# A change to a kernel

A Trainium2 kernel in raw Bass. Each change is traced through the code before it is run; then its result is given, and at the end why.

## The inputs

From the reference program:

~~~python
D_MODEL = 1024
BATCH = 1
SEQ = 512
DEPTH = 2
CHUNK = 64
Q_BLOCK = 128
NORM_EPS = 1e-5
NEG_INF = -1e30
MAX_POS_OFFSET = 4096
MLA_HEADS = 6
MLA_NOPE = 64
MLA_ROPE = 32
MLA_V = 64
MLA_Q_RANK = 256
MLA_KV_RANK = 128
MLA_WIDTH = MLA_HEADS * MLA_V
ROPE_THETA = 10000.0
SSM_GROUPS = 24
SSM_CH = 16
SSM_STATE = 64
SSM_WIDTH = SSM_GROUPS * SSM_CH
STEP_MIN = 1e-3
STEP_MAX = 1e-1
SB_HEADS = 4
SB_DIM = 64
SB_WIDTH = SB_HEADS * SB_DIM
MIX_WIDTH = MLA_WIDTH + SSM_WIDTH + SB_WIDTH
IN_WIDTHS = (MLA_Q_RANK, MLA_KV_RANK, MLA_ROPE, SSM_WIDTH, SB_WIDTH, SB_WIDTH, SB_WIDTH)
IN_WIDTH = MLA_Q_RANK + MLA_KV_RANK + MLA_ROPE + SSM_WIDTH + 3 * SB_WIDTH
MEM_LEN = 256
MEM_HEADS = 4
MEM_HEAD_DIM = D_MODEL // MEM_HEADS
PEER_HEADS = 8
PEER_N_KEYS = 128
PEER_EXPERTS = PEER_N_KEYS * PEER_N_KEYS
PEER_TOPK = 16
PEER_KEY_DIM = 128
PEER_BLOCK = 128
DN_ALPHA = (2 * DEPTH) ** 0.25
DN_BETA = (8 * DEPTH) ** -0.25
kernel_name = 'hybrid_mla_s5_stickbreak_peer_deepnorm'
~~~

The reference program's inputs, by name, type and shape:

~~~text
x: float32 [1, 512, 1024]
mem: float32 [1, 256, 1024]
positions: int32 [1, 512]
w_in: float32 [2, 1024, 1568]
g_cq: float32 [2, 256]
g_ckv: float32 [2, 128]
w_uq: float32 [2, 256, 576]
w_ukv: float32 [2, 128, 768]
ssm_lam_re: float32 [2, 24, 64]
ssm_lam_im: float32 [2, 24, 64]
ssm_log_step: float32 [2, 24]
ssm_b_re: float32 [2, 24, 64, 16]
ssm_b_im: float32 [2, 24, 64, 16]
ssm_c_re: float32 [2, 24, 16, 64]
ssm_c_im: float32 [2, 24, 16, 64]
ssm_d: float32 [2, 24, 16]
w_glu: float32 [2, 384, 384]
b_glu: float32 [2, 384]
g_mix: float32 [2, 1024]
w_out: float32 [2, 1024, 1024]
ln_mix_g: float32 [2, 1024]
ln_mix_b: float32 [2, 1024]
w_mq: float32 [2, 1024, 1024]
w_mkv: float32 [2, 1024, 2048]
w_mo: float32 [2, 1024, 1024]
ln_mem_g: float32 [2, 1024]
ln_mem_b: float32 [2, 1024]
w_pq: float32 [2, 1024, 2048]
peer_sub_keys: float32 [2, 8, 2, 128, 128]
peer_u: float32 [2, 16384, 1024]
peer_v: float32 [2, 16384, 1024]
ln_ffn_g: float32 [2, 1024]
ln_ffn_b: float32 [2, 1024]
~~~

## The kernel

This version passes the check below. Parts that the changes do not touch are left out, as marked.

~~~python
import math
from contextlib import ExitStack
import numpy as np
from concourse import bass, mybir
F32 = mybir.dt.float32
F16 = mybir.dt.float16
I32 = mybir.dt.int32
U32 = mybir.dt.uint32
ACT = mybir.ActivationFunctionType
ALU = mybir.AluOpType
AX = mybir.AxisListType
P = 128
D, SEQ, DEPTH = 1024, 512, 2
KT, NT = D // P, SEQ // P
# ... lines 15 to 18 left out
BH, BD = 4, 64
# ... lines 20 to 66 left out
def split_high(m, act, r, k, slot=None, used=None):
# ... lines 68 to 70 left out
    m.nc.scalar.activation(m.wh[:, slot, :], m.wf[:, k, :], ACT.Copy, scale=WS).then_inc(m.high_done, 1)
# ... lines 72 to 81 left out
def project(m, out, slot, xh, xl, n, order=range(KT), part=slice(0, KT), ready=None):
    wh, wl = (w[:, slot, :].rearrange("p (k c) -> p k c", k=KT) for w in (m.wh, m.wl))
    for i, k in enumerate(order[part]):
# ... lines 85 to 90 left out
def project_rows(m, outs, slot, xh, xl):
    wh, wl = (w[:, slot, :].rearrange("p (k c) -> p k c", k=KT) for w in (m.wh, m.wl))
    for b, out in enumerate(outs):
# ... lines 94 to 127 left out
def ln_act_sd(m, act, n, bank_var):
# ... lines 129 to 131 left out
    m.nc.scalar.activation(m.rs[:, 1, :], m.rs[:, 0, :], ACT.Exp, scale=-0.5).then_inc(n.sd, 1)
# ... lines 133 to 228 left out
def half_act_sd(m, act, n, bank_var, h):
# ... lines 230 to 233 left out
    m.nc.scalar.activation(m.rs[:, 1, half(h)], m.rs[:, 0, half(h)], ACT.Exp, scale=-0.5).then_inc(n.sd, 1)
# ... lines 235 to 317 left out
def setup(nc, m, a):
    x = a.x.rearrange("(k p) t -> p k t", p=P)
    with nc.Block() as block:
# ... lines 321 to 330 left out
        def _(pool):
            nc.gpsimd.memset(m.ones[:, :], 1.0)
            nc.gpsimd.memset(m.full[:, :], -1.0)
            nc.gpsimd.memset(m.rows[:, 0:1], 0.0)
            nc.gpsimd.memset(m.rows[:, 1:2], float(EB * PK))
# ... lines 336 to 344 left out
            for out, src, op, base, step_, cm, fill in (
                    (m.ident, m.ones, ALU.is_equal, 0, -1, 1, 0.0),
                    (m.tri, m.full, ALU.is_ge, 0, -1, 1, 0.0),
# ... lines 348 to 361 left out
        def _(act):
            for f in range(KT):
                act.wait_ge(m.s_x[f * X_PIECES // KT], 16)
                nc.scalar.activation(m.xh[:, f, :], m.xT[:, f, :], ACT.Copy, scale=XS).then_inc(m.yh_done, 1)
# ... lines 366 to 373 left out
    TT, OP = nc.vector.tensor_tensor, ALU
# ... lines 375 to 383 left out
    TT, OP = nc.vector.tensor_tensor, ALU
# ... lines 385 to 404 left out
    TT, OP = nc.vector.tensor_tensor, ALU
# ... lines 406 to 416 left out
    TT, OP = nc.vector.tensor_tensor, ALU
# ... lines 418 to 427 left out
    TT, OP = nc.vector.tensor_tensor, ALU
# ... lines 429 to 448 left out
def sb_cols(a):
    return {0: 0, 1: 512, 3: 896, 2: 1024}[a], SEQ - P * a
# ... lines 451 to 460 left out
SB_W = 1280
SB_STEPS = 5
SB_PARTS = (slice(0, 512), slice(512, SB_W))
SB_IN = ((0,), (1, 3, 2))
def mixer(nc, m, a, layer):
# ... lines 466 to 471 left out
    qsb, ksb, vsb = w.take([2, SEQ]), w.take([2, SEQ]), w.take([NT, BH * BD])
    qh, kh, vm = w.take([MH, SEQ]), w.take([MH, SEQ]), w.take([NT, MH * MV])
# ... lines 474 to 479 left out
    both = w.take([3, SEQ])
# ... lines 481 to 489 left out
    sp_, later, wt = w.take([SB_W]), w.take([SB_W]), w.take([SB_W])
# ... lines 491 to 494 left out
    w.at = share + 3 * SB_W
# ... lines 496 to 512 left out
    nmx, rsum, rinv = small.take([2]), small.take([MH * NT]), small.take([MH * NT])
    half_glu = small.take([3])
    y = [qh[:, 2 * j, :] for j in range(3)] + [u[:, j, :] for j in range(3)] + [qsb[:, j, :] for j in range(2)]
    B = [m.ps[:, b, :] for b in range(8)]
    TT, STT, TS = nc.vector.tensor_tensor, nc.vector.scalar_tensor_tensor, nc.vector.tensor_scalar
    MM = nc.tensor.matmul
    EVAC = N_IN + 10
    def in_bank(n):
        return B[n % 2 if n < BH else 0]
# ... lines 522 to 533 left out
    def head_rows(x, h):
        return x.rearrange("p (b z v) -> p b z v", b=NT, z=2)[:, :, h % 2, :]
# ... lines 536 to 549 left out
    dest = [cq[:, 0, :], cq[:, 1, :], ckv[:, 0, :], kr[:, 0, :], kr[:, 1, :], u[:, 0, :], u[:, 1, :],
            u[:, 2, :], qsb[:, 0, :], qsb[:, 1, :], ksb[:, 0, :], ksb[:, 1, :]]
    iters = [(h, b) for h in range(MH) for b in range(NT)]
    def sync(sp):
# ... lines 554 to 556 left out
        for n in range(RING, T_MQ):
            load_tile(m, sp, a.proj[layer, n], n // RING, n % RING)
            if n == RING + 1:
# ... lines 560 to 564 left out
                for z, dst in enumerate((qh, kh)):
# ... lines 566 to 572 left out
            if n == T_U + 15:
                sp.wait_ge(m.moved_out, 16 * GROUPS)
                sp.wait_ge(m.prepared, 2)
# ... lines 576 to 580 left out
            if n == N_IN + 2 * RING - 1:
                for j in range(GROUPS):
                    sp.wait_ge(m.ssm_y, j + 1)
# ... lines 584 to 589 left out
    def tensor(pe):
        pe.sem_inc(m.tile_used, RING)
        def sb_scores(h):
            rows = slice(64 * (h % 2), 64 * (h % 2) + 64)
            for s in range(NT):
                o, n = sb_cols(s)
                last = MM(m.zb[:, o:o + n], ksb[rows, h // 2, s * P:(s + 1) * P],
                          qsb[rows, h // 2, s * P:], start=True, stop=True)
            return last
        for n in range(N_IN):
# ... lines 600 to 602 left out
            if n == T_VSB:
                sb_scores(0).then_inc(m.sb_z, 1)
            if n < T_VSB:
                last = project(m, B[n % 2], n % RING, m.xh, m.xl, SEQ)
            else:
                last = project_rows(m, [B[n % 2][:, b * P:(b + 1) * P] for b in range(NT)], n % RING,
                                    m.xh, m.xl)
            last.then_inc(m.tile_used, 1)
            if n == T_KRS + 1:
                pe.wait_ge(m.lat_sq, 2)
                for c in range(2):
                    MM(B[2], m.ones[:, :], rt[:, c, :], start=(c == 0), stop=(c == 1))
                pe.wait_ge(m.lat_sq, 3)
                MM(B[3], m.ones[:, :], rt[:, 2, :], start=True, stop=True).then_inc(m.lat_sum, 1)
        pe.wait_ge(m.weights, 16 * N_SMALL)
        pe.wait_ge(m.lat_done, 3)
        def turn_powers(t):
            if t == 0:
                pe.wait_ge(m.prepared, 1)
# ... lines 622 to 627 left out
        for i in range(3):
            pe.wait_ge(m.evac, N_IN + i - 1)
            for c in range(2):
                last = MM(B[(N_IN + i) % 2], uq[:, c, i * P:(i + 1) * P], cq[:, c, :],
# ... lines 632 to 635 left out
        for i in range(3):
            pe.wait_ge(m.evac, N_IN + 3 + i - 1)
            MM(B[(N_IN + 3 + i) % 2], ukv[:, i * P:(i + 1) * P], ckv[:, 0, :], start=True, stop=True)\
                .then_inc(m.up, 1)
            turn_powers(3 + i)
        for b in range(NT):
            pe.wait_ge(m.evac, N_IN + 6 + b - 1)
            MM(B[(N_IN + 6 + b) % 2][:, 0:MH * MV], ckv[:, 0, b * P:(b + 1) * P], ukv[:, MH * NOPE:],
               start=True, stop=True).then_inc(m.up, 1)
        pe.wait_ge(m.prepared, 3)
        pe.wait_ge(m.in_out, 6)
        for st in range(ST):
            j, q = st // 4, st % 4
            out = B[7][32 * q:32 * q + 32, j * P:(j + 1) * P]
            for part, weights in ((slice(0, 32), cz), (slice(32, P), cc)):
                for z in range(2):
                    rhs = weights[:, z, st, :] if part.start == 0 else \
                        weights[:, z, st, 0:STRIDE - 1, :].rearrange("p o c -> p (o c)")
                    last = MM(out[:, part], bs[:, z, st, :], rhs, start=(z == 0), stop=(z == 1))
        last.then_inc(m.in_turned, 1)
        def turned_queries(r):
            if r:
                pe.wait_ge(m.rot_done, r)
            for s in range(2):
                o = MH * NOPE + (2 * s + r) * 96
                for c in range(2):
                    last = MM(B[2 + s][0:96, :], uq[:, c, o:o + 96], cq[:, c, :], start=(c == 0), stop=(c == 1))
# ... lines 663 to 665 left out
        def ssm_in(n):
            if n == 0:
                pe.wait_ge(m.moved_back, 16 * STRIDE * GROUPS)
            if n >= 2:
                pe.wait_ge(m.ssm_mul, n - 1 if n <= BH else n)
            for i in range(2):
                for z in range(2):
                    st = 2 * n + i
                    last = MM(cols(in_bank(n), 2 * z + i), in_weights(z, st), inputs_of(st), start=True, stop=True)
            last.then_inc(m.ssm_bu, 1)
        def ssm_out(n):
            j = n // 2
            if n == 0:
                pe.wait_ge(m.rot_done, 2)
                pe.wait_ge(m.prepared, 4)
                pe.wait_ge(m.evac, EVAC + 1)
            pe.wait_ge(m.ssm_prod, n + 1)
            if n % 2 == 0 and j >= 2:
                pe.wait_ge(m.ssm_y, j - 1)
            for i in range(2):
                st = 2 * n + i
                out = cols(B[2 + j % 2], st % 4)
                MM(out, direct(st), inputs_of(st), start=True, stop=False)
                for z in range(2):
                    state = hh[:, n % 2, z, i * NS:(i + 1) * NS - 1]
                    last = MM(out[:, 1:NS], cc[:, z, st, :, :].rearrange("p o c -> p (o c)"), state,
                              start=False, stop=(z == 1))
            last.then_inc(m.ssm_read, 1)
        def sb_values(h):
            rows = slice(64 * (h % 2), 64 * (h % 2) + 64)
            pe.wait_ge(m.sb_wm, h + 1)
            if h == 2:
                pe.wait_ge(m.sb_y, 1)
            for s in range(NT):
                o, n = sb_cols(s)
                last = MM(B[7][rows, s * P:], vsb[:, s, h * BD:(h + 1) * BD], wt[:, o:o + n],
                          start=(s == 0), stop=(s == NT - 1))
            last.then_inc(m.sb_o, 1)
        ssm_in(0)
# ... lines 705 to 719 stand in the diff
            MM(m.zb[:, o0 + P:o0 + 2 * P], m.full[:, :], sp_[:, o1:o1 + P], start=False, stop=False)
            pe.wait_ge(m.sb_sp, SB_STEPS * h + 5)
            MM(m.zb[:, o1 + 2 * P:o1 + 3 * P], m.full[:, :], later[:, 2 * P:3 * P], start=False, stop=True)
            MM(m.zb[:, o0 + 2 * P:o0 + 4 * P], m.full[:, :], later[:, 0:2 * P], start=False, stop=True)\
                .then_inc(m.sb_t, 1)
            if h == 0:
# ... lines 726 to 732 stand in the diff
                sb_values(h)
            if h == 2:
                ssm_in(BH)
        def mla_s(i):
            h, b = iters[i]
            if i >= 3:
                pe.wait_ge(m.mla_e, i - 2)
            n = P * (b + 1)
            MM(score_bank(i)[:, 0:n], qh[:, h, b * P:n], kh[:, h, 0:n], start=True, stop=True)\
                .then_inc(m.mla_sc, 1)
        def mla_t(i):
            h, b = iters[i]
            n = turning(i)
            pe.wait_ge(m.mla_e, i + 1)
            if n >= 1:
                pe.wait_ge(m.mla_pt, n)
            for c in range(b + 1):
                last = nc.tensor.transpose(B[3][:, c * P:(c + 1) * P],
                                           prob[:, i % 2, c * P:(c + 1) * P], m.ident[:, :])
            last.then_inc(m.mla_tr, 1)
        def mla_o(i):
            h, b = iters[i]
            pe.wait_ge(m.mla_pt, turning(i) + 1)
            if i == 0:
                pe.wait_ge(m.sb_y, 2)
            if h >= 2 and b == 0:
                pe.wait_ge(m.mla_p, h - 1)
            for c in range(b + 1):
                last = MM(head_rows(values_bank(h), h)[:, b, :], probT[:, i % 2, c * P:(c + 1) * P],
                          vm[:, c, h * MV:(h + 1) * MV], start=(c == 0), stop=(c == b))
            last.then_inc(m.mla_av, 1)
        def mla_pair(j):
            n = pair_turning(j)
            pe.wait_ge(m.mla_p, 2 * j + 2)
            pe.wait_ge(m.mla_pt, n)
            for b in range(NT):
                last = nc.tensor.transpose(B[3][:, b * P:(b + 1) * P],
                                           rows_out[:, j % 2, b * P:(b + 1) * P], m.ident[:, :])
# ... lines 771 to 777 stand in the diff
        ssm_out(BH - 1)
        sb_values(BH - 1)
        def glu_product(j, c):
            if (j, c) == (0, 0):
                pe.wait_ge(m.glu_in, 16)
            if j == 0:
                pe.wait_ge(m.gelu_done, (3, 4, 6)[c])
            if (j, c) == (2, 0):
                pe.wait_ge(m.glu_sig, 7)
            last = MM(glu_bank(j), glu[:, c, j * P:(j + 1) * P], u[:, c, :], start=(c == 0), stop=(c == 2))
            if c == 2:
                last.then_inc(m.glu_mm, 1)
        def square_sum(g, f):
            pe.wait_ge(m.grp_sq, SQUARED.index(f) + 1)
            if f == 0:
                pe.wait_ge(m.mla_e, len(iters) - 2)
            tiles = ((0, 1, 2), (6, 7), SSM_TILES)[g]
            MM(B[GROUP_BANK[g]], m.ones[:, :], square_of(f), start=(f == tiles[0]), stop=(f == tiles[-1]))\
                .then_inc(m.grp_sum, 1)
        for i in range(len(iters)):
            if i + 2 < len(iters):
                mla_s(i + 2)
            if i == 1:
                ssm_out(BH)
                pe.wait_ge(m.ssm_y, 2)
            if i == PIECES:
                ssm_out(BH + 1)
# ... lines 805 to 845 left out
        pe.wait_ge(m.mla_e, len(iters))
        pe.wait_ge(m.mla_pt, turning(len(iters) - 1) + 1)
# ... lines 848 to 865 left out
                pe.wait_ge(m.ln_mix.res_added, N_OUT - 1 + t)
            else:
                pe.wait_ge(m.kv_out, t - 1)
            if t < N_MK:
                last = project(m, B[t % 2][:, 0:MEM], n % RING, mh, ml, MEM)
            else:
                last = project_rows(m, [B[t % 2][:, b * P:(b + 1) * P] for b in range(MT)], n % RING, mh, ml)
            last.then_inc(m.tile_used, 1)
        pe.wait_ge(m.mem_low, 1)
        memory_tile(0)
        ln_pe_sums(m, pe, m.ln_mix, B[2])
        memory_tile(1)
        ln_pe_var(m, pe, m.ln_mix, B[3], 0)
        memory_tile(2)
        ln_pe_var(m, pe, m.ln_mix, B[3], 1)
        memory_tile(3)
        ln_pe_var(m, pe, m.ln_mix, B[3], 2)
        ln_pe_var(m, pe, m.ln_mix, B[3], 3)
        for t in range(4, N_MK + N_MV):
            memory_tile(t)
    def scalar(act):
        AF = nc.scalar.activation
        def stick(h):
            act.wait_ge(m.sb_z, h + 1)
            if h >= 1:
# ... lines 891 to 900 stand in the diff
        for n in range(N_IN):
            act.wait_ge(m.tile_used, n + 1 + RING)
            if n < T_VSB:
                bank, out = B[n % 2], dest[n]
                if T_U <= n < T_QSB:
                    bank = bank.rearrange("p (k o) -> p o k", o=STRIDE)
                    out = out.rearrange("p (o k) -> p o k", o=STRIDE)
                AF(out, bank, ACT.Copy, scale=UNSCALE * (SB_SCALE if T_QSB <= n < T_KSB else 1.0))\
                    .then_inc(m.evac, 1)
            else:
                c = (n - T_VSB) * P
                AF(vsb[:, :, c:c + P], B[n % 2].rearrange("p (b c) -> p b c", b=NT), ACT.Copy,
                   scale=UNSCALE).then_inc(m.evac, 1)
            if n < N_IN + N_OUT - RING:
                split_high(m, act, (n + RING) // RING, n % RING)
            if n <= 2:
                act.wait_ge(m.evac, n + 1)
                AF(rt[:, n, :], dest[n], ACT.Square).then_inc(m.lat_sq, 1)
            if n == T_KRS + 2:
                act.wait_ge(m.lat_sum, 1)
                AF(m.rs[:, 0, :], B[2], ACT.Ln, scale=1.0 / QR, bias=m.eps[:, :])
                AF(m.rs[:, 1, :], B[3], ACT.Ln, scale=1.0 / KVR, bias=m.eps[:, :]).then_inc(m.lat_sd, 1)
                act.wait_ge(m.lat_sd, 1)
                AF(m.rs[:, :, :], m.rs[:, :, :], ACT.Exp, scale=-0.5).then_inc(m.lat_sd, 1)
            if n == T_KRS + 4:
                act.wait_ge(m.mem_in, 16)
                AF(mh[:, :, :], memf, ACT.Copy, scale=XS).then_inc(m.mem_high, 1)
            if n == 4:
                act.wait_ge(m.turned, 2)
                AF(m.sinT[:, :], m.sinT[:, :], ACT.Sin)
                AF(m.cosT[:, :], m.cosT[:, :], ACT.Sin).then_inc(m.turned, 1)
                act.preload_act_table_set(LOG_EXP)
            if n == 1:
                act.wait_ge(m.ssm_args, 1)
                AF(v.r, v.lrs, ACT.Exp)
                AF(v.sin, v.a0, ACT.Sin)
                AF(v.cos, v.a1, ACT.Sin).then_inc(m.ssm_trig, 1)
                act.preload_act_table_set(LOG_EXP)
            if n == T_VSB - 1:
                act.wait_ge(m.prepared, 2)
                stick(0)
        for i in range(10):
            act.wait_ge(m.up, i + 1)
            bank = B[(N_IN + i) % 2]
            if i < 6:
                for z in range(2):
                    last = AF((qh, kh)[i // 3][0:NOPE, 2 * (i % 3) + z, :], bank[64 * z:64 * z + 64, :], ACT.Copy,
                              scale=MLA_SCALE if i >= 3 else 1.0)
            else:
                if i == 6:
                    act.wait_ge(m.in_turned, 6)
# ... lines 952 to 957 stand in the diff
            for o in range(STRIDE):
                rows, n = slice(32 * o, 32 * o + 32), P - 32 * o
                AF(direct_a.rearrange("p (j q n) -> p j q n", j=2, q=4)[rows, :, q, 32 * o:], lags[:, 0:2, 0:n], ACT.Copy)
                last = AF(direct_b.rearrange("p (q n) -> p q n", q=4)[rows, q, 32 * o:], lags[:, 2, 0:n], ACT.Copy)
        last.then_inc(m.evac, 1)
# ... lines 963 to 978 stand in the diff
            AF(sig[:, j, :], u[:, j, :], ACT.Square, scale=GELU_CUBE ** 0.5).then_inc(m.glu_sig, 1)
        def glu_tanh(j):
            act.wait_ge(m.gelu_done, (1, 2, 5)[j])
            AF(sig[:, j, :], sig[:, j, :], ACT.Tanh, scale=GELU_SCALE).then_inc(m.glu_sig, 1)
        def glu_gate(j):
            act.wait_ge(m.glu_mm, j + 1)
            AF(sig[:, j, :], glu_bank(j), ACT.Tanh, scale=0.25, bias=half_glu[:, j:j + 1]).then_inc(m.glu_sig, 1)
        def square(f):
            if f == 2:
                act.wait_ge(m.grp_sum, 1)
            AF(square_of(f), y[f], ACT.Square, scale=SSM_PART if f in SSM_TILES else 1.0).then_inc(m.grp_sq, 1)
        def rms(n, k, need, width):
            act.wait_ge(m.grp_sum, need)
            AF(grs[:, k, :], B[GROUP_BANK[k]], ACT.Ln, scale=1.0 / width, bias=m.eps[:, :]).then_inc(m.grp_sd, 1)
            act.wait_ge(m.grp_sd, 2 * n + 1)
            AF(grs[:, k, :], grs[:, k, :], ACT.Exp, scale=-0.5).then_inc(m.grp_sd, 1)
        def high(i):
            f = Y_ORDER[i]
            if i == 0:
                act.wait_ge(m.tile_used, N_IN + RING)
            act.wait_ge(m.y_norm, i + 1)
            AF(*in_time(m.xh[:, f, :], y[f], f in SSM_TILES), ACT.Copy,
               scale=XS * SSM_PART if f in SSM_TILES else XS).then_inc(m.yh_done, 1)
        def mla_copy(i):
            n = P * (iters[i][1] + 1)
            act.wait_ge(m.mla_tr, turning(i) + 1)
            if i >= 2:
                act.wait_ge(m.mla_av, i - 1)
            AF(probT[:, i % 2, 0:n], B[3][:, 0:n], ACT.Copy).then_inc(m.mla_pt, 1)
        def mla_out(j):
            act.wait_ge(m.mla_tr, pair_turning(j) + 1)
            AF(y[j], B[3], ACT.Copy).then_inc(m.mla_pt, 1)
        for i, (h, b) in enumerate(iters):
# ... lines 1012 to 1014 left out
            act.wait_ge(m.mla_nm, i + 1)
            if i >= 2:
                act.wait_ge(m.mla_tr, turning(i - 2) + 1)
            AF(prob[:, i % 2, 0:n], score_bank(i)[:, 0:n], ACT.Exp,
               bias=nmx[:, i % 2:i % 2 + 1], accum_out=rsum[:, i:i + 1]).then_inc(m.mla_e, 1)
            if i == 1:
                act.wait_ge(m.sb_o, BH)
                AF(y[7], B[7], ACT.Copy).then_inc(m.sb_y, 1)
# ... lines 1023 to 1034 left out
            if i == TAN + 4:
                act.wait_ge(m.sb_y, 2)
# ... lines 1037 to 1045 left out
            if i == GATE + 4:
                rms(0, 1, 2, BH * BD)
                act.wait_ge(m.mla_pt, pair_turning(1) + 1)
# ... lines 1049 to 1063 left out
        act.wait_ge(m.mla_pt, pair_turning(2) + 1)
# ... lines 1065 to 1073 left out
        def memory_tile(t):
            n = T_KV + t
            act.wait_ge(m.tile_used, n + 1 + RING)
            if t < N_MK:
                last = AF(km[:, t, :], B[t % 2][:, 0:MEM], ACT.Copy, scale=UNSCALE)
            else:
                c = (t - N_MK) * P
                last = AF(vmem[:, :, c:c + P], B[t % 2][:, 0:MEM].rearrange("p (b c) -> p b c", b=MT), ACT.Copy,
# ... lines 1082 to 1099 left out
    def gpsimd(pool):
# ... lines 1101 to 1142 left out
        box = [P, 2, COARSE, FINE]
        t = tmp[:, 0:UW].rearrange("p (s a b) -> p s a b", s=2, a=COARSE)
        def masks(h):
            pool.wait_ge(m.sb_w, h + 1)
            for s in range(NT):
                o, _n = sb_cols(s)
                last = PT(wt[:, o:o + P], wt[:, o:o + P], m.before[:, :], ALU.mult)
            last.then_inc(m.sb_wm, 1)
        for q in range(UNITS):
            if 2 <= q:
                masks(q - 2)
            c, s = (tab[:, q % 2, z].rearrange("p (s a b) -> p s a b", s=2, a=COARSE) for z in range(2))
            if q >= 2:
                pool.wait_ge(m.ssm_prod, q - 1)
            cf, sf = (fine[:, z, 2 * q:2 * q + 2, 0:FINE].unsqueeze(2).to_broadcast(box) for z in range(2))
            cg, sg = (coarse[:, z, 2 * q:2 * q + 2, :].unsqueeze(3).to_broadcast(box) for z in range(2))
            PT(c, cg, cf, ALU.mult)
            step(PT(t, sg, sf, ALU.mult))
            step(PT(c, c, t, ALU.subtract))
            PT(s, sg, cf, ALU.mult)
            step(PT(t, cg, sf, ALU.mult))
            step(PT(s, s, t, ALU.add))
            pool.sem_inc(m.table, 1)
        ln_pool(m, pool, m.ln_mix, par)
    def vector(dve):
# ... lines 1168 to 1174 stand in the diff
                    o, _n = sb_cols(s)
                    last = TT(sp_[:, o:o + P], sp_[:, o:o + P], m.before[:, :], ALU.mult)
                last.then_inc(m.sb_sp, 1)
            dve.wait_ge(m.sb_sp, SB_STEPS * h + 4)
            (o1, _), (o2, _), (o3, _) = (sb_cols(s) for s in range(1, NT))
            step(TT(later[:, 2 * P:3 * P], sp_[:, o2 + P:o2 + 2 * P], sp_[:, o3:o3 + P], ALU.add))
            TT(later[:, 0:P], sp_[:, o1 + P:o1 + 2 * P], sp_[:, o2:o2 + P], ALU.add)
            TT(later[:, P:2 * P], sp_[:, o1 + 2 * P:o1 + 3 * P], later[:, 2 * P:3 * P], ALU.add).then_inc(m.sb_sp, 1)
        dve.sem_inc(m.split_done, 2 * RING)
        for n in range(N_IN):
            split_low(m, dve, (n + RING) // RING, n % RING)
            if n == 0:
                ssm_angles(m, dve, step, par, v)
            if n == 1:
                dve.wait_ge(m.params, 32)
                step(nc.vector.tensor_copy(ang, turns.bitcast(I32)))
                step(TS(ang, ang, m.freq[:, 0:1], None, ALU.mult))
                reduce_angle(nc, step, m.sinT[:, :], turns, ang, False)
                dve.sem_inc(m.turned, 1)
            if n == 2:
                ssm_factors(m, dve, step, par, v)
            if n == 3:
                reduce_angle(nc, step, m.cosT[:, :], turns, ang, True)
                dve.sem_inc(m.turned, 1)
            if n == 4:
                ssm_out_weights(m, dve, step, v, cz, turned_out)
            if n in (5, 6, 8):
# ... lines 1202 to 1207 left out
                if lag == STRIDE - 1:
                    dve.sem_inc(m.prepared, 1)
# ... lines 1210 to 1216 left out
            if n == T_KRS + 5:
# ... lines 1218 to 1224 left out
                dve.sem_inc(m.prepared, 1)
# ... lines 1226 to 1228 left out
            for o in {T_KRS + 7: (0, 1), T_KRS + 8: (2,), T_KRS + 9: (3,)}.get(n, ()):
                ssm_out_power(m, step, v, [cc[:, z, :, o - 1, :] if o else cz[:, z] for z in range(2)],
                              [cc[:, z, :, o, :] for z in range(2)])
                if o >= 2:
                    dve.sem_inc(m.prepared, 1)
# ... lines 1234 to 1259 left out
        def ssm_turn(n):
            if n:
                dve.wait_ge(m.ssm_prod, n)
            c, s = table_of(n)
            dve.wait_ge(m.table, n + 1)
            dve.wait_ge(m.ssm_bu, n + 1)
            bu = in_bank(n).rearrange("p (z t) -> p z t", z=2)
            TT(pr[:, 0], bu, c, ALU.mult)
            TT(pr[:, 1], bu, s, ALU.mult).then_inc(m.ssm_mul, 1)
        def ssm_mix(n):
            dve.wait_ge(m.ssm_mul, n + 1)
            TT(vv[:, 0, :], pr[:, 0, 0, :], pr[:, 1, 1, :], ALU.add)
            step(TT(vv[:, 1, :], pr[:, 0, 1, :], pr[:, 1, 0, :], ALU.subtract))
# ... lines 1273 to 1277 left out
        def ssm_back(n):
            c, s = table_of(n)
            TT(pr[:, 0], gg, c, ALU.mult)
            step(TT(pr[:, 1], gg, s, ALU.mult))
        def ssm_state(n):
            if n >= 2:
                dve.wait_ge(m.ssm_read, n - 1)
            TT(hh[:, n % 2, 0, :], pr[:, 0, 0, :], pr[:, 1, 1, :], ALU.subtract)
            TT(hh[:, n % 2, 1, :], pr[:, 1, 0, :], pr[:, 0, 1, :], ALU.add).then_inc(m.ssm_prod, 1)
        def ssm_skip(j):
            dve.wait_ge(m.ssm_read, 2 * j + 2)
            for st in range(4 * j, 4 * j + 4):
                x = inputs_of(st)
                last = STT(x, x, par[:, PAR["ssm_d"]][:, st:st + 1], cols(B[2 + j % 2], st % 4), ALU.mult, ALU.add)
            last.then_inc(m.ssm_y, 1)
        def ssm(n):
            ssm_turn(n)
            ssm_mix(n)
            ssm_scan(n, 0)
            step(ssm_scan(n, 1))
            ssm_back(n)
            ssm_state(n)
        def ssm_scans(n):
            ssm_scan(n, 0)
            step(ssm_scan(n, 1))
        def mla_max(i):
            n, k = P * (iters[i][1] + 1), i % 2
            dve.wait_ge(m.mla_sc, i + 1)
            if i >= 2:
                dve.wait_ge(m.mla_e, i - 1)
            nc.vector.reduce_max(nmx[:, k:k + 1], score_bank(i)[:, 0:n], AX.X, negate=True).then_inc(m.mla_nm, 1)
        def head_scale(h):
            dve.wait_ge(m.mla_av, NT * h + NT)
            if h >= 4:
                dve.wait_ge(m.mla_tr, pair_turning(h // 2 - 2) + 1)
            own = slice(NT * h, NT * h + NT)
# ... lines 1314 to 1329 stand in the diff
        ssm_scans(3)
        ssm_skip(0)
# ... lines 1332 to 1337 stand in the diff
        ssm_scans(4)
        mla_max(1)
        ssm_back(4)
        ssm_state(4)
        def gelu_argument(j):
            dve.wait_ge(m.glu_sig, (1, 2, 5)[j])
            STT(sig[:, j, :], sig[:, j, :], 1.0, u[:, j, :], ALU.add, ALU.mult).then_inc(m.gelu_done, 1)
        def gelu_twice(j):
            dve.wait_ge(m.glu_sig, (3, 4, 6)[j])
            STT(u[:, j, :], sig[:, j, :], 1.0, u[:, j, :], ALU.add, ALU.mult).then_inc(m.gelu_done, 1)
        def gated(j):
            dve.wait_ge(m.glu_sig, 7 + j)
            dve.wait_ge(m.glu_mm, 3)
            STT(u[:, j, :], sig[:, j, :], 1.0, u[:, j, :], ALU.add, ALU.mult).then_inc(m.gelu_done, 1)
        TS(half_glu, par[:, PAR["b_glu"]], 0.5, None, ALU.mult)
        def norm(k, need, tiles):
            dve.wait_ge(m.grp_sd, 2 * need)
            for i in tiles:
                f = Y_ORDER[i]
                STT(y[f], y[f], par[:, PAR["g_mix"]][:, f:f + 1], grs[:, k, :], ALU.mult, ALU.mult)\
                    .then_inc(m.y_norm, 1)
        def low(i):
            f = Y_ORDER[i]
            dve.wait_ge(m.yh_done, i + 1)
            low_part, value = in_time(m.xl[:, f, :], y[f], f in SSM_TILES)
            high_part, _ = in_time(m.xh[:, f, :], y[f], f in SSM_TILES)
            STT(low_part, value, XS * SSM_PART if f in SSM_TILES else XS, high_part, ALU.mult, ALU.subtract)\
                .then_inc(m.yl_done, 1)
        for i in range(len(iters)):
# ... lines 1367 to 1370 left out
            if i >= 6 and i % NT == 2:
                head_scale((i - 6) // NT)
            if i == 0:
                ssm_turn(BH + 1)
            if i == 1:
                ssm_mix(BH + 1)
            if i == 2:
                ssm_scan(BH + 1, 0)
            if i == 3:
                step(ssm_scan(BH + 1, 1))
            if i == 4:
                ssm_back(BH + 1)
            if i == 5:
                ssm_state(BH + 1)
# ... lines 1385 to 1445 left out
def memory(nc, m, a, layer):
# ... lines 1447 to 1452 left out
    MM = nc.tensor.matmul
    iters = [(h, b) for h in range(XH) for b in range(NT)]
# ... lines 1455 to 1463 left out
    def tensor(pe):
# ... lines 1465 to 1473 left out
        def scores(i):
# ... lines 1475 to 1478 left out
            for c in range(PAIR):
                last = MM(B[2 + i % 2][:, 0:MEM], q[:, PAIR * h + c, b * P:(b + 1) * P],
# ... lines 1481 to 1490 left out
        def values(h):
            pe.wait_ge(m.mem_pt, NT * (h + 1))
            for f in range(PAIR):
# ... lines 1494 to 1496 left out
                for c in range(MT):
                    last = MM(B[6 + f], vm[:, c, n * P:(n + 1) * P], probT[:, h % 2, c, :],
# ... lines 1499 to 1533 left out
        for j, f in enumerate(MO_LATE):
# ... lines 1535 to 1545 left out
    def scalar(act):
        AF = nc.scalar.activation
        def query(f):
            n = T_MQ + f
            act.wait_ge(m.tile_used, n + 1 + RING)
            AF(q[:, f, :], B[f % 2], ACT.Copy, scale=UNSCALE).then_inc(m.q_out, 1)
            split_high(m, act, (n + RING) // RING, n % RING)
        def exps(i):
# ... lines 1554 to 1556 left out
            AF(prob[:, i % 2, :], B[2 + i % 2][:, 0:MEM], ACT.Exp, scale=MEM_SCALE,
               bias=nmx[:, i % 2:i % 2 + 1], accum_out=rsum[:, i % 2:i % 2 + 1]).then_inc(m.mem_e, 1)
        def copy(i):
# ... lines 1560 to 1563 left out
            AF(probT[:, h % 2, :, b * P:(b + 1) * P],
               B[4 + i % 2][:, 0:MEM].rearrange("p (c t) -> p c t", c=MT), ACT.Copy)\
                .then_inc(m.mem_pt, 1)
        def high(h):
            for f in range(PAIR):
                n = PAIR * h + f
                act.wait_ge(m.mem_av, n + 1)
                AF(m.xh[:, n, :], B[6 + f], ACT.Copy, scale=XS).then_inc(m.mem_yh, 1)
# ... lines 1572 to 1647 left out
        def residual(f, t, bank, count, last=False):
# ... lines 1649 to 1705 left out
ST_N = NT - 1
# ... lines 1707 to 1753 left out
def experts(nc, m, a, layer):
    w = Region(m.work, m.words)
    scores = w.take([NT, PH * 2, PK])
# ... lines 1757 to 1774 left out
    v = Region(scores.rearrange("p a h n -> p (a h n)"), NT * PH * 2 * PK)
# ... lines 1776 to 1803 left out
    TT, STT, TS = nc.vector.tensor_tensor, nc.vector.scalar_tensor_tensor, nc.vector.tensor_scalar
    MM = nc.tensor.matmul
# ... lines 1806 to 1811 left out
    def sync(sp):
# ... lines 1813 to 1821 left out
        def keep(j):
            sp.wait_ge(m.tile_out, N_PQ + j + 1 + 2)
            sp.dma_start(m.hid[j], gst[j % RING]).then_inc(m.g_out[j % RING], 16)
            for tt in range(1, NT):
                c = j + SOONER - spread_slots(tt).stop
                if c in range(STORES if tt < NT - 1 else HEAD):
                    sp.wait_ge(m.staged, tt * CPT + 2)
                    store_gates(tt, c, m.gates_out if tt < NT - 1 else m.gates_head)
        for j in range(EB):
            if j >= LATER:
                keep(j - LATER)
# ... lines 1833 to 1842 left out
        for g in range(LAST_KEPT + 1):
# ... lines 1844 to 1852 left out
            for k in range(RING):
                if EB + g * RING + k - LATER < EB:
                    keep(EB + g * RING + k - LATER)
                block(g, k)
            if g % KEPT_PACE == 0:
                c = HEAD + g // KEPT_PACE
                store_gates(NT - 1, c, m.gates_kept[(c - HEAD) // KEPT])
# ... lines 1860 to 1868 left out
    def tensor(pe):
        pe.sem_inc(m.scored, 2)
        pe.sem_inc(m.spread, 2)
        def score(r, k):
# ... lines 1873 to 1875 left out
            for b in range(NT):
                last = MM(B[2 + k % 2][:, b * P:(b + 1) * P], qb[:, k % 2, b * P:(b + 1) * P],
# ... lines 1878 to 1919 left out
        for f in range(KT):
            last = nc.tensor.transpose(B[4 + f // NT][:, (f % NT) * P:(f % NT + 1) * P], m.xT[:, f, 0:P],
# ... lines 1922 to 1927 left out
        with pe.Fori(0, ST_N) as tt:
# ... lines 1929 to 1934 left out
            for z, x in enumerate((first, second, gate)):
# ... lines 1936 to 1939 left out
            with pe.Fori(0, R_CHUNK) as i:
                for k in range(RING):
                    projected_others(tt * R_TOK + i + (R_PQ + R_PICK + R_SEL + 2), k)
                    for c in range(k * CPH, (k + 1) * CPH):
# ... lines 1944 to 1946 left out
                        for t in range(TC):
                            out = B[4 + 2 * (c % 2) + t // 4][:, (t % 4) * P:(t % 4 + 1) * P]
                            MM(out, bhi[c % 2][:, :, t], ahot[c % 2][:, t // TI, :, t % TI], start=True, stop=False)
                            last = MM(out, blo[c % 2][:, :, t], ahot[c % 2][:, t // TI, :, t % TI], start=False,
# ... lines 1951 to 1955 left out
        def add_block(g, k, first=False, last=False):
            wait_tile(m, pe, g + (R_0 + R_PQ + R_U), k)
            pe.wait_ge(m.prod_done, g * RING + (k + 1))
            for f in ([2, 3, 4, 5, 6, 7, 0, 1] if first else range(KT)):
# ... lines 1960 to 1964 left out
                MM(out, m.wh[:, k, c], ph[:, k, :], start=first, stop=False)
                MM(out, m.wh[:, k, c], pl[:, k, :], start=False, stop=False)
                done = MM(out, m.wl[:, k, c], ph[:, k, :], start=False, stop=last)
# ... lines 1968 to 1981 left out
        for f in range(KT - 4):
            pe.wait_ge(m.ln_ffn.res_added, f + 1)
            MM(B[0], m.ones[:, :], m.xT[:, f, :], start=(f == 0), stop=False)
        for z, f in enumerate(FFN_PAIRS):
            pe.wait_ge(m.ln_ffn.res_added, f + 2 + z)
            last = MM(B[0], m.ones[:, :], m.rs[:, z, :], start=False, stop=(z == 1))
        last.then_inc(m.ln_ffn.sum, 1)
        ln_pe_vars(m, pe, m.ln_ffn, B[1])
    def scalar(act):
# ... lines 1991 to 1998 left out
        def keep_scores(i):
            act.wait_ge(m.scored, i + (1 + 2))
            AF(scores[:, :, i, :], B[2 + i % 2].rearrange("p (b n) -> p b n", b=NT), ACT.Copy)\
                .then_inc(m.sc_copied, 1)
        for i in range(N_PQ):
# ... lines 2004 to 2006 left out
            AF(qb[:, k % 2, :], B[4 + k if r == 0 else k % 2], ACT.Copy, scale=UNSCALE).then_inc(m.tile_out, 1)
# ... lines 2008 to 2012 left out
        AF(xtok, m.ps[:, 4:6, :].rearrange("p b t -> p (b t)"), ACT.Copy).then_inc(m.xtok_in, 1)
# ... lines 2014 to 2019 left out
        def product_high(g, k):
            act.wait_ge(m.multiplied, g * RING + (k + 1))
            AF(ph[:, k, :], gw[:, k, 0, :], ACT.Copy, scale=XS).then_inc(m.prod_high, 1)
# ... lines 2023 to 2025 left out
        for j in range(EB):
            for tt in range(NT):
                if j == pick_slot(tt) + 2:
                    act.wait_ge(m.best, tt + 1)
                    AF(gate, gate, ACT.Exp).then_inc(m.gate_e, 1)
                if tt and j == pick_slot(tt) + RING + TURN:
                    act.wait_ge(m.sel_turned, tt)
                    AF(firstT, B[2][:, 0:P], ACT.Copy).then_inc(m.sel_high, 1)
                    AF(secondT, B[2][:, P:2 * P], ACT.Copy).then_inc(m.sel_high, 1)
                    AF(ghi, B[2][:, 2 * P:3 * P], ACT.Copy, scale=GS).then_inc(m.sel_high, 1)
# ... lines 2036 to 2041 left out
            for tt in range(1, NT):
                slots = spread_slots(tt)
                if j in slots:
                    if tt > 1 and j == slots.start:
                        act.wait_ge(m.gates_out, 16 * STORES * (tt - 1))
                    for c in range(CPH):
                        n = (j - slots.start) * CPH + c
                        act.wait_ge(m.spread, (tt - 1) * CPT + n + 1 + 2)
                        AF(stage[:, :, n * TC:(n + 1) * TC],
                           m.ps[:, 4 + 2 * (n % 2):6 + 2 * (n % 2), :].rearrange("p z (t i) -> p i (z t)", i=P),
                           ACT.Copy, scale=1 / GS).then_inc(m.staged, 1)
# ... lines 2053 to 2062 left out
    def gpsimd(pool):
# ... lines 2064 to 2074 left out
        rows = a.experts.rearrange("l e p d -> (l e p) d")
        for i in range(N_SEL):
            if i >= GR:
                pool.wait_ge(m.added, i - GR + 2)
            pool.indirect_dma_start(vrow[:, i % GR, :], None, rows,
# ... lines 2080 to 2082 left out
    def vector(dve):
# ... lines 2084 to 2101 left out
        def sums(out, first_n, a0, b_n):
            rows = out.rearrange("p (a b) -> p a b", b=b_n)
            return TT(rows, first_n[0][:, a0:a0 + rows.shape[1]].unsqueeze(2).to_broadcast(list(rows.shape)),
                      first_n[1][:, 0:b_n].unsqueeze(1).to_broadcast(list(rows.shape)), ALU.add)
        def lists_of(tt):
            return lists.get(tt, (tv, ti, bv, bp))
        def choose_lists(which):
            jobs = []
            for z, (tt, hc) in enumerate(which):
# ... lines 2111 to 2113 left out
        def choose_sums(which):
            jobs = []
            for z, (tt, h) in enumerate(which):
# ... lines 2117 to 2224 left out
        TS(uidx, flat_id, m.rows[:, 0:1], None, ALU.add)
        TS(vidx, flat_id, m.rows[:, 1:2], None, ALU.add).then_inc(m.idx_ready, 1)
        for tt in range(1, NT):
# ... lines 2228 to 2239 left out
            for n, j in enumerate(spread_slots(tt), 2):
# ... lines 2241 to 2277 left out
                add_row(g * RING + k, g, k)
        split_low(m, dve, R_0 + R_PQ + 2 * R_U, 0)
        product_low(R_U - 1, RING - 1)
        for k in range(RING):
            add_row((R_U - 1) * RING + k, R_U - 1, k)
        for k in range(1, RING - 1):
            split_low(m, dve, R_0 + R_PQ + 2 * R_U, k)
        TS(m.rows[:, 0:1], m.rows[:, 0:1], float(EB * PK), None, ALU.add)
        TS(m.rows[:, 1:2], m.rows[:, 1:2], float(2 * EB * PK), None, ALU.add)
        dve.wait_ge(m.x_back, 16)
        for f in range(KT):
            if f < KT - 1:
                dve.wait_ge(m.out_done, f + 1)
            else:
                dve.wait_ge(m.tile_used, (R_0 + R_PQ + 2 * R_U) * RING + RING)
            STT(m.xT[:, f, :], B[f], UNSCALE / ALPHA, m.xT[:, f, :], ALU.mult, ALU.add).then_inc(m.ln_ffn.res_added, 1)
            if f in FFN_PAIRS:
                z = FFN_PAIRS.index(f)
                dve.wait_ge(m.ln_ffn.res_added, f + 1 + z)
                TT(m.rs[:, z, :], m.xT[:, f - 1, :], m.xT[:, f, :], ALU.add).then_inc(m.ln_ffn.res_added, 1)
        ln_params(m, dve, m.ln_ffn, par)
        split_low(m, dve, R_0 + R_PQ + 2 * R_U, RING - 1)
        step.restart()
        ln_dve(m, dve, m.ln_ffn, B[0])
    return sync, tensor, scalar, gpsimd, vector
# ... lines 2303 to 2309 stand in the diff
sc_copied best gate_e selected sel_turned sel_high hot spread
staged gates_out gates_head gw_used multiplied prod_high prod_done out_done xtok_turned xtok_in idx_ready dots dots_gelu added
x_saved x_back second_hot moved_out moved_back in_turned in_out""".split()
X_PIECES = 4
SETUP_SEMAPHORES = "s_x0 s_x1 s_x2 s_x3 s_small s_pool".split()
LATE_SEMAPHORES = "turned mo_half zeroed gates_kept0 gates_kept1 gates_kept2".split()
NORM_SEMAPHORES = "res_added sum centred sq var sd params out even even_out odd_out low".split()
def program(nc, inputs, out, depth=DEPTH):
    with ExitStack() as ctx:
        def sb(name, shape, dt=F32):
            return ctx.enter_context(nc.sbuf_tensor(name, shape, dt))
        a = Named()
        (a.x, a.mem, a.positions, a.freq, a.mask, a.par, a.proj, a.experts, a.urows, a.keys, a.uq, a.ukv, a.glu,
         a.cz, a.bs) = (inputs[n] for n in INPUTS)
        a.tiles = a.proj
        a.proj = a.tiles[0:DEPTH * N_PROJ].rearrange("(l n) p c -> l n p c", l=DEPTH)
        m = Named()
        m.nc = nc
        m.row_in = [ctx.enter_context(nc.semaphore(f"row_in{k}")) for k in range(GR)]
# ... lines 2329 to 2335 stand in the diff
         m.mem_e, m.mem_p, m.mem_tr, m.mem_pt, m.mem_av, m.mem_yh, m.mem_yl, m.keys_in, m.tile_out, m.act_step,
         m.dve_step, m.pool_step, m.scored, m.sc_copied, m.best, m.gate_e,
         m.selected, m.sel_turned, m.sel_high, m.hot, m.spread, m.staged, m.gates_out, m.gates_head,
         m.gw_used, m.multiplied, m.prod_high, m.prod_done, m.out_done, m.xtok_turned, m.xtok_in, m.idx_ready,
         m.dots, m.dots_gelu, m.added, m.x_saved, m.x_back, m.second_hot, m.moved_out, m.moved_back, m.in_turned,
         m.in_out) = sems
        m.loaded = [ctx.enter_context(nc.semaphore(f"loaded{k}")) for k in range(RING)]
        m.g_out = [ctx.enter_context(nc.semaphore(f"g_out{k}")) for k in range(RING)]
        m.gw_in = [ctx.enter_context(nc.semaphore(f"gw_in{k}")) for k in range(RING)]
        norms = []
        for name in ("mix", "mem", "ffn"):
            n = Named()
            own = [ctx.enter_context(nc.semaphore(f"ln_{name}_{x}")) for x in NORM_SEMAPHORES]
            (n.res_added, n.sum, n.centred, n.sq, n.var, n.sd, n.params, n.out, n.even, n.even_out, n.odd_out,
             n.low) = own
            n.g, n.b = PAR[f"ln_{name}_g"], PAR[f"ln_{name}_b"]
            norms.append((n, own))
        m.ln_mix, m.ln_mem, m.ln_ffn = (n for n, _ in norms)
        nums = [s.num for s in [*sems, *m.loaded, *m.g_out, *m.gw_in, *(s for _, own in norms for s in own)]]
        m.xT = sb("xT", [P, KT, SEQ])
        m.xh, m.xl = sb("xh", [P, KT, SEQ], F16), sb("xl", [P, KT, SEQ], F16)
        m.wf = sb("wf", [P, RING, D])
        m.wh, m.wl = sb("wh", [P, RING, D], F16), sb("wl", [P, RING, D], F16)
        m.sq = sb("sq", [P, 2, LN_W, SEQ])[:, :, :, :]
        m.sqf = m.sq.rearrange("p a b t -> p (a b) t")
        m.gain, m.bias = sb("gain", [P, KT]), sb("bias", [P, KT])
        m.rs = sb("rs", [P, 2, SEQ])
        m.ident, m.ones, m.full, m.tri, m.before = (
            sb(n, [P, P]) for n in ("ident", "ones", "full", "tri", "before"))
# ... lines 2365 to 2372 left out
        m.ps = ctx.enter_context(nc.psum_tensor("ps", [P, 8, SEQ], F32))
        m.zb = m.ps[:, 4:7, :].rearrange("p b t -> p (b t)")
# ... lines 2375 to 2379 left out
        m.rows = sb("rows", [P, 2])
# ... lines 2381 to 2429 left out
def layouts(i):
# ... lines 2431 to 2438 left out
    for b in range(NT):
# ... lines 2440 to 2471 left out
    for z, (b, c) in enumerate(((i["ssm_b_re"], i["ssm_c_re"]), (i["ssm_b_im"], i["ssm_c_im"]))):
# ... lines 2473 to 2490 left out
~~~

## The check

Each version is built for the chip and then run in the instruction-level simulator with its race detector on. The run must end, and the outputs must be finite and agree with the reference within bounds. A version can fail by a data race, a semaphore race, a deadlock, NaN or inf, wrong values, a read of memory that it has not written, or a refusal by the build. The simulator fills memory that was never written with NaN and refuses most reads of bytes that still belong to an earlier tile.

## Change 1, to the kernel above

~~~diff
--- before.py
+++ after.py
@@ -705,15 +705,11 @@
         for h in range(BH):
             rows = slice(64 * (h % 2), 64 * (h % 2) + 64)
             for i, part in enumerate(SB_IN):
-                pe.wait_ge(m.sb_sp, SB_STEPS * h + 2 * i + 1)
+                pe.wait_ge(m.sb_sp, SB_STEPS * h + 2 * i + 2)
+                pe.wait_ge(m.act_step, 8 * h + 7 + i)
                 for s in part:
                     o, n = sb_cols(s)
-                    MM(m.zb[:, o:o + n], ksb[rows, h // 2, s * P:(s + 1) * P], qsb[rows, h // 2, s * P:],
-                       start=(s < NT - 1), stop=False)
-                pe.wait_ge(m.sb_sp, SB_STEPS * h + 2 * i + 2)
-                for s in part:
-                    o, n = sb_cols(s)
-                    MM(m.zb[:, o:o + n], m.tri[:, :], sp_[:, o:o + n], start=False, stop=False)
+                    MM(m.zb[:, o:o + n], m.tri[:, :], sp_[:, o:o + n], start=(s < NT - 1), stop=False)
             (o0, _), (o1, _), (o2, _), (o3, _) = (sb_cols(s) for s in range(NT))
             MM(m.zb[:, o2 + P:o2 + 2 * P], m.full[:, :], sp_[:, o3:o3 + P], start=False, stop=True)
             MM(m.zb[:, o1 + P:o1 + 2 * P], m.full[:, :], sp_[:, o2:o2 + P], start=False, stop=False)
@@ -726,7 +722,7 @@
                 turned_queries(1)
             if h + 1 < BH:
                 ssm_in(h + 1)
-                pe.wait_ge(m.sb_w, h + 1)
+                pe.wait_ge(m.sb_sum, h + 1)
                 sb_scores(h + 1).then_inc(m.sb_z, 1)
                 if h:
                     ssm_out(h - 1)
@@ -771,7 +767,7 @@
             last.then_inc(m.mla_tr, 1)
         ssm_out(BH - 2)
         pe.wait_ge(m.rot_done, 2)
-        pe.wait_ge(m.sb_w, BH)
+        pe.wait_ge(m.sb_sum, BH)
         mla_s(0)
         mla_s(1)
         ssm_in(BH + 1)
@@ -891,10 +887,16 @@
                 act.wait_ge(m.sb_t, h)
             for i, c in enumerate(SB_PARTS):
                 AF(sp_[:, c], m.zb[:, c], ACT.Abs).then_inc(m.act_step, 1)
-                act.wait_ge(m.act_step, 6 * h + 3 * i + 1)
+                act.wait_ge(m.act_step, 8 * h + 3 * i + 1)
                 AF(sp_[:, c], sp_[:, c], ACT.Exp, scale=-1.0).then_inc(m.act_step, 1)
-                act.wait_ge(m.act_step, 6 * h + 3 * i + 2)
+                act.wait_ge(m.act_step, 8 * h + 3 * i + 2)
                 AF(sp_[:, c], sp_[:, c], ACT.Ln, bias=1.0).then_inc(m.act_step, 1)
+        def keep(h):
+            if h:
+                act.wait_ge(m.sb_o, h)
+            for i, c in enumerate(SB_PARTS):
+                act.wait_ge(m.sb_sp, SB_STEPS * h + 2 * i + 1)
+                AF(wt[:, c], m.zb[:, c], ACT.Copy).then_inc(m.act_step, 1)
         act.wait_ge(m.params, 32)
         AF(v.step, par[:, PAR["log_step"]], ACT.Exp).then_inc(m.ssm_exp, 1)
         act.sem_inc(m.high_done, RING)
@@ -952,6 +954,8 @@
                 last = AF(vm[:, i - 6, :], bank[:, 0:MH * MV], ACT.Copy)
             last.then_inc(m.evac, 1)
         act.wait_ge(m.in_turned, 7)
+        act.wait_ge(m.prepared, 4)
+        keep(0)
         act.wait_ge(m.zeroed, 1)
         for q in range(4):
             lags = B[7][32 * q:32 * q + 32, 0:GROUPS * P].rearrange("p (j n) -> p j n", j=GROUPS)
@@ -963,16 +967,15 @@
         for h in range(BH):
             if h:
                 stick(h)
+                keep(h)
             if h == 1:
                 act.wait_ge(m.rot_done, 2)
                 act.dma_start(glu, a.glu[layer].rearrange("p (a c) -> p a c", a=3)).then_inc(m.glu_in, 16)
             if h == 2:
                 act.wait_ge(m.sb_o, h)
                 AF(y[6], B[7], ACT.Copy).then_inc(m.sb_y, 1)
-            act.wait_ge(m.sb_t, h + 1)
-            if h >= 1:
-                act.wait_ge(m.sb_o, h)
-            AF(wt[:, :], m.zb[:, 0:SB_W], ACT.Exp).then_inc(m.sb_w, 1)
+            act.wait_ge(m.sb_sum, h + 1)
+            AF(wt[:, :], wt[:, :], ACT.Exp).then_inc(m.sb_w, 1)
         def glu_square(j):
             act.wait_ge(m.ssm_y, GROUPS)
             act.wait_ge(m.moved_back, 16 * STRIDE * (GROUPS + j + 1))
@@ -1168,7 +1171,7 @@
         step = Steps(dve, m.dve_step)
         def stick_sums(h):
             for i, c in enumerate(SB_PARTS):
-                dve.wait_ge(m.act_step, 6 * h + 3 * i + 3)
+                dve.wait_ge(m.act_step, 8 * h + 3 * i + 3)
                 STT(sp_[:, c], m.zb[:, c], 0.0, sp_[:, c], ALU.max, ALU.add).then_inc(m.sb_sp, 1)
                 dve.wait_ge(m.sb_sp, SB_STEPS * h + 2 * i + 1)
                 for s in SB_IN[i]:
@@ -1314,16 +1317,27 @@
             step(nc.vector.reciprocal(rinv[:, own], rsum[:, own]))
             TT(head_rows(rows_out[:, h // 2 % 2, :], h), head_rows(values_bank(h), h),
                rinv[:, own].unsqueeze(2).to_broadcast([P, NT, MV]), ALU.mult).then_inc(m.mla_p, 1)
+        def sum_up(h):
+            dve.wait_ge(m.sb_t, h + 1)
+            dve.wait_ge(m.act_step, 8 * h + 8)
+            TT(wt[:, :], m.zb[:, 0:SB_W], wt[:, :], ALU.add).then_inc(m.sb_sum, 1)
         turn_queries(0)
+        sum_up(0)
         ssm(0)
         turn_queries(1)
         stick_sums(1)
-        ssm(1)
+        ssm_turn(1)
+        ssm_mix(1)
+        sum_up(1)
+        ssm_scans(1)
+        ssm_back(1)
+        ssm_state(1)
         ssm_turn(2)
         ssm_mix(2)
         stick_sums(2)
         ssm_scans(2)
         ssm_back(2)
+        sum_up(2)
         ssm_state(2)
         ssm_turn(3)
         ssm_mix(3)
@@ -1332,6 +1346,7 @@
         stick_sums(3)
         ssm_back(3)
         ssm_state(3)
+        sum_up(3)
         ssm_turn(4)
         ssm_mix(4)
         mla_max(0)
@@ -2303,7 +2318,7 @@
 INPUTS = "x mem positions freq mask par proj experts urows keys uq ukv glu cz bs".split()
 SEMAPHORES = """prepared split_done tile_used high_done params weights evac lat_sq lat_sum
 lat_done up rot rot_done ssm_exp ssm_args ssm_trig table ssm_bu ssm_mul ssm_prod ssm_read
-ssm_y sb_z sb_sp sb_t sb_w sb_wm sb_o sb_y mla_sc mla_nm mla_e mla_p mla_tr mla_pt mla_av
+ssm_y sb_z sb_sp sb_t sb_sum sb_w sb_wm sb_o sb_y mla_sc mla_nm mla_e mla_p mla_tr mla_pt mla_av
 gelu_done glu_in glu_mm glu_sig grp_sq grp_sum y_norm yh_done yl_done
 lat_sd grp_sd mem_in mem_high mem_low kv_out q_out mem_sc mem_nm mem_e mem_p mem_tr mem_pt mem_av
 mem_yh mem_yl keys_in tile_out act_step dve_step pool_step scored
@@ -2329,7 +2344,7 @@
         sems = [ctx.enter_context(nc.semaphore(name)) for name in SEMAPHORES]
         (m.prepared, m.split_done, m.tile_used, m.high_done, m.params, m.weights, m.evac, m.lat_sq, m.lat_sum, m.lat_done, m.up, m.rot, m.rot_done,
          m.ssm_exp, m.ssm_args, m.ssm_trig, m.table, m.ssm_bu, m.ssm_mul, m.ssm_prod, m.ssm_read,
-         m.ssm_y, m.sb_z, m.sb_sp, m.sb_t, m.sb_w, m.sb_wm, m.sb_o, m.sb_y, m.mla_sc, m.mla_nm, m.mla_e,
+         m.ssm_y, m.sb_z, m.sb_sp, m.sb_t, m.sb_sum, m.sb_w, m.sb_wm, m.sb_o, m.sb_y, m.mla_sc, m.mla_nm, m.mla_e,
          m.mla_p, m.mla_tr, m.mla_pt, m.mla_av, m.gelu_done, m.glu_in, m.glu_mm, m.glu_sig,
          m.grp_sq, m.grp_sum, m.y_norm, m.yh_done, m.yl_done,
          m.lat_sd, m.grp_sd, m.mem_in, m.mem_high, m.mem_low, m.kv_out, m.q_out, m.mem_sc, m.mem_nm,
~~~

### Trace

1. Hunks in order.
- PE head loop: the score recompute into `m.zb` (banks 4 to 6) and its wait `sb_sp >= 5h+2i+1` go. The `tri` matmul takes `start=(s < NT - 1)` and waits `sb_sp >= 5h+2i+2` and `act_step >= 8h+7+i`.
- PE before `sb_scores(h + 1)`: waits `sb_sum` in place of `sb_w`.
- PE before `mla_s(0)`: waits `sb_sum >= 4`.
- ACT `stick`: `act_step` stride 6 becomes 8. New `keep(h)` copies `m.zb` into `wt`, two increments.
- ACT: `prepared >= 4`, then `keep(0)`, after the `up` loop.
- ACT head loop: `keep(h)` after `stick(h)`; Exp runs in place on `wt` after `sb_sum`; the `sb_t` and `sb_o` waits before it go.
- DVE `stick_sums`: stride 8.
- DVE new `sum_up(h)`: `wt = zb + wt`; `ssm(1)` is spelled out in its parts.
- DVE `sum_up(3)` after `ssm_state(3)`.
- New semaphore `sb_sum` in both lists, same position, after `sb_t`.

2. `act_step` counts. Head 0: `stick` gives 1 to 6, `keep` gives 7 and 8. Head 1: 9 to 14, then 15 and 16. Head 3: 25 to 30, then 31 and 32. Only ACT increments it, and the Trainium skill page "PSUM — Partial Sum Buffer" states that the ScalarE queue is strict FIFO. DVE waits 8h+3 and 8h+6, the two Ln results. PE waits 8h+7 and 8h+8, the two copies. `sum_up` waits 8h+8. All match. `act_step` is in the shared list; whether `memory` or `experts` count on its value is in lines left out. The printed ACT code of those phases does not name it.

3. Zero regions. `sb_cols`: s=0 at 0 with width 512 (bank 4); s=1 at 512, width 384 (bank 5, columns 0 to 383); s=3 at 896, width 128 (bank 5, columns 384 to 511); s=2 at 1024, width 256 (bank 6). Order in part 1 is 1, 3, 2. The same PSUM page states that a first matmul clears the written bits of its whole bank on the quadrants it writes, and a later one without the flag overwrites where the bit is clear. s=1 starts and clears bank 5 on all 128 partitions; s=3 has `start=False`, finds clear bits and overwrites the old scores; s=2 starts bank 6; s=0 starts bank 4. The `full` matmuls land on columns just written by `tri` (for example `o2 + P` = 1152 to 1279, `o0 + 2P` = 256 to 511) and accumulate. So `zb` holds tri·sp plus full·sp and full·later, and `sum_up` adds z from `wt`. The exponent argument equals the old z + sums.

4. PSUM bank sharing during a head. `keep` part 0 reads bank 4 after `sb_sp >= 5h+1`, the STT that read bank 4. DVE's next PSUM read is the part 1 STT on banks 5 and 6. `keep` part 1 waits `sb_sp >= 5h+3`, after that STT. PE writes bank 4 after `act_step 8h+7` and `sb_sp 5h+2`, banks 5 and 6 after 8h+8 and 5h+4. `sum_up` reads banks 4 to 6 after `sb_t h+1`; the next PE write there waits `sb_sum h+1`. `stick(h+1)` reads only after `sb_z`. Each bank has one engine at a time. `sum_up` has one PSUM input and one SBUF input, fp32, which is legal on DVE.

5. `wt` chain for h ≥ 1. `keep(h)` waits `sb_o >= h`; `sb_values(h-1)` waited `sb_wm h`, which waited `sb_w h`, so Exp, masks and the PE read of the previous head all precede the overwrite. `sum_up(h)` follows the copies; Exp follows `sb_sum`; `masks` follows `sb_w`. The removed `sb_o` wait is carried by `keep`. All 1280 columns are written by the two parts (0:512, 512:1280) before the first read.

6. Does `keep(h)`'s `sb_o` wait close a cycle? The line `sb_values(h)` ends the branch `if h + 1 < BH`, so `sb_o` h comes in PE iteration h-1. It needs `masks(h-1)`, at Pool trip q = h+1, before that trip's `ssm_prod` wait. Pool trip q-1 waits `ssm_prod >= q-2`: for `masks(1)`, trip 2 needs `ssm_prod 1` from `ssm(0)`, done earlier. For `masks(2)`, trip 3 needs `ssm_prod 2` from `ssm_state(1)`. No dependence on `keep(h)`.

7. Head 0 by hand. `stick_sums(0)` is not in the printed DVE order; its place is in lines 1234 to 1259, left out. `prepared 4` comes in the DVE `N_IN` loop; PE already waits `prepared 3` before `in_turned` 7. `keep(0)` needs `sb_sp 1` and 3. PE: `ssm_in(0)`, tri after `act_step` 7 and 8, `sb_t 1`, `turned_queries(1)` after `rot_done 1`, which DVE's `turn_queries(0)` gives before `sum_up(0)`. `ssm_in(1)` has n < 2 and no wait. DVE `sum_up(0)` gives `sb_sum 1`; PE issues `sb_scores(1)`. If `stick_sums(0)` sat behind something needing `evac EVAC+1` (the lags copy, now after `keep(0)`), a cycle would exist; `turn_queries` and lines 1234 to 1259 are not printed.

8. Heads 1 to 3. DVE: `ssm(0)`, `turn_queries(1)`, `stick_sums(1)`, `ssm_turn(1)` (`ssm_bu 2` from iteration 0, table 2), `sum_up(1)` waits `sb_t 2`, which needs `keep(1)` and `sb_sp 10`, both reachable. PE iteration 1: `ssm_in(2)` waits `ssm_mul 1`; `sb_sum 2`; `ssm_out(0)` waits `ssm_prod 1`. Head 2: `ssm_turn(2)` needs table 3, after `masks(0)`, fine. `sum_up(2)` waits `sb_t 3`; PE iteration 1 has finished `sb_values(1)`. PE iteration 2: `ssm_in(3)` waits `ssm_mul 2`, `ssm_out(1)` waits `ssm_prod 2`, `ssm_in(4)` waits `ssm_mul 3` from `ssm_turn(2)`, all earlier on DVE. `ssm_state(2)` waits `ssm_read 1`. Head 3: `ssm_turn(3)` needs table 4, after `masks(1)`; `ssm_skip(0)` needs `ssm_read 2` from `ssm_out(1)`, after `sb_sum 3`, which came earlier. `ssm_state(3)` needs `ssm_read 2`. `sum_up(3)` waits `sb_t 4`, needing `keep(3)` and `sb_o 3`; `masks(2)` at trip 4 follows trip 3's `ssm_prod 2`. No cycle appears. At h=2 the `y[6]` copy gives `sb_y 1` before `sb_values(2)` needs it.

9. Earlier first write of `wt`. Formerly the first write came after `sb_t 1`; now `keep(0)` writes after `in_turned 7` and `prepared 4`. `w.at = share + 3 * SB_W` shows that `sp_, later, wt` sit in a shared region; its other users are in lines 481 to 494, left out. `stick(0)` guards `sp_` with `prepared 2`, and the new `prepared 4` covers the last DVE preparation step.

10. Removed recompute: `qsb` and `ksb` are now last read by `sb_scores`, earlier than before. `y[6]` (`qsb[:, 0]`) is written after `sb_o 2`, after `sb_scores(1)`. `mla_s(0)` now waits for DVE's read of `zb`, the last reader of those banks, instead of ACT's.

11. Weighing. Counts, zero regions, bank turns and waits close on printed lines. The riskiest new access is `keep(0)` writing `wt` in the shared region, closed by `act.wait_ge(m.in_turned, 7)` as far as printed; next is a cycle through the unprinted place of `stick_sums(0)`. No fault is certain. The forecast is a pass.

Verdict before the run: it passes the check (chance of passing: 73 in 100).

### Result

The version passed the check.

## Why change 1 passed

A near version failed with a data race:

~~~text
PsumBankConflict: PSUM bank conflict (core 0): Activation READ(ps) and the earlier DVE READ(ps) both use PSUM bank 4, partitions 0-31, and nothing orders them: the earlier instruction is DVE instruction #143 and engine Activation is only synchronized with DVE instructions through #142.
[cut]
~~~

From that version to this one:

~~~diff
--- before.py
+++ after.py
@@ -710,5 +710,5 @@
                 for s in part:
                     o, n = sb_cols(s)
-                    MM(m.zb[:, o:o + n], m.tri[:, :], sp_[:, o:o + n], start=(s < NT - 1), stop=(s == 3))
+                    MM(m.zb[:, o:o + n], m.tri[:, :], sp_[:, o:o + n], start=(s < NT - 1), stop=False)
             (o0, _), (o1, _), (o2, _), (o3, _) = (sb_cols(s) for s in range(NT))
             MM(m.zb[:, o2 + P:o2 + 2 * P], m.full[:, :], sp_[:, o3:o3 + P], start=False, stop=True)
@@ -895,5 +895,6 @@
             if h:
                 act.wait_ge(m.sb_o, h)
-            for c in SB_PARTS:
+            for i, c in enumerate(SB_PARTS):
+                act.wait_ge(m.sb_sp, SB_STEPS * h + 2 * i + 1)
                 AF(wt[:, c], m.zb[:, c], ACT.Copy).then_inc(m.act_step, 1)
         act.wait_ge(m.params, 32)
~~~

The change adds another read of the scores in `m.zb`. ScalarE's `keep` copies `m.zb[:, c]` into `wt`, and VectorE's `STT(sp_[:, c], m.zb[:, c], 0.0, ...)` in `stick_sums` reads the same columns. Both are released by the same Ln: the STT waits `act_step >= 8 * h + 3 * i + 3`, and the copy follows that Ln in ScalarE's queue; without its `sb_sp` wait nothing puts the copy after the STT.

The Trainium skill page "PSUM — Partial Sum Buffer" gives the rule: two engines on one bank and quadrant at once raise a collision, a read against a read included, and colliding readers mostly get wrong data. The message agrees.

The line that keeps it right is `act.wait_ge(m.sb_sp, SB_STEPS * h + 2 * i + 1)` in `keep`. For head 0 the values are 1 and 3, the increments attached to the two STTs: 1 for bank 4 (columns 0:512), 3 for banks 5 and 6 (512:1280).

The near version lacked that wait. Its message names an Activation read and an earlier DVE read, #143, on bank 4, partitions 0-31, with Activation synchronized only through #142. The only wait that differs stands before the copies in `keep`, and bank 4 is part 0, so the pair is a part 0 copy of `keep` and a part 0 STT of `stick_sums`, likely those of head 0. The other line that differs sets only the `stop` flag of a TensorE matmul, which is neither of the two reads. Before the change ScalarE's later read of `m.zb` was the Exp behind `sb_t`, which PE raised after the `sb_sp` waits.

On a chip. No chip run of this version is shown, and a pass in the simulator leaves that open.

The trace in hindsight. The forecast was right. Step 4 decided it: `keep` reads bank 4 after `sb_sp >= 5h+1` and banks 5 and 6 after `5h+3`. Step 11 ranked the `wt` write in `keep(0)` riskiest; the near run points to the PSUM reads.

Step 8's "`ssm_in(4)` waits `ssm_mul 3` from `ssm_turn(2)`" stands: n=4 ≤ BH gives n−1 = 3. Step 6's "For `masks(1)`, trip 2 needs `ssm_prod 1`" stands too: trip 2 waits q−1 = 1. 

Steps 2, 7 and 9 rested on left-out lines; the pass settles those doubts in the simulator: no cycle through `stick_sums(0)`, no race on `wt`.

To carry over. When a change adds a ScalarE or VectorE read of a PSUM bank that the other engine also reads, check for a wait from which the other reader's completion follows, bank by bank. A shared producer wait does not order two readers, and reads against reads collide.
